# A change to a kernel

A Trainium2 kernel in Tile. Each change is traced through the code before it is run; then its result is given, and at the end why.

## The inputs

From the reference program:

~~~python
D_MODEL = 1024
BATCH = 1
SEQ = 512
DEPTH = 1
CHUNK = 64
EPS = 1e-6
A_HEADS = 8
A_HEAD_DIM = 64
A_WIDTH = A_HEADS * A_HEAD_DIM
KV_RANK = 128
IDX_HEADS = 4
IDX_DIM = 64
TOPK_MAX = 256
Q_BLOCK = 128
S5_WIDTH = 512
S5_GROUP = 16
S5_GROUPS = S5_WIDTH // S5_GROUP
S5_STATE = 64
DT_MIN = 0.001
DT_MAX = 0.1
C_HEADS = 4
C_HEAD_DIM = 128
C_WIDTH = C_HEADS * C_HEAD_DIM
C_CONV = 4
D_FF = 2816
FFN_CONV = 3
N_BRANCH = 3
IN_SPLITS = (A_WIDTH, KV_RANK, IDX_HEADS * IDX_DIM, IDX_DIM, IDX_HEADS,
             S5_WIDTH,
             3 * C_WIDTH, C_WIDTH, C_HEADS, C_HEADS,
             N_BRANCH * D_MODEL)
N_IN = (A_WIDTH + KV_RANK + IDX_HEADS * IDX_DIM + IDX_DIM + IDX_HEADS + S5_WIDTH
        + 3 * C_WIDTH + C_WIDTH + 2 * C_HEADS + N_BRANCH * D_MODEL)
kernel_name = 'hybrid_dsa_s5_gdn_encoder'
_first_inputs = setup_inputs
_narrow_inputs = setup_inputs
~~~

The reference program's inputs, by name, type and shape:

~~~text
x: float32 [1, 512, 1024]
attn_norm_g: float32 [1, 1024]
w_in: float32 [1, 1024, 6604]
kv_norm_g: float32 [1, 128]
w_uk: float32 [1, 128, 8, 64]
w_uv: float32 [1, 128, 8, 64]
w_proj_a: float32 [1, 512, 1024]
s5_a_re: float32 [1, 32, 64]
s5_a_im: float32 [1, 32, 64]
s5_log_dt: float32 [1, 32]
s5_b_re: float32 [1, 32, 64, 16]
s5_b_im: float32 [1, 32, 64, 16]
s5_c_re: float32 [1, 32, 16, 64]
s5_c_im: float32 [1, 32, 16, 64]
s5_d: float32 [1, 512]
w_glu: float32 [1, 512, 512]
w_proj_b: float32 [1, 512, 1024]
gdn_conv_w: float32 [1, 4, 1536]
gdn_a_log: float32 [1, 4]
gdn_dt_bias: float32 [1, 4]
gdn_norm_g: float32 [1, 128]
w_proj_c: float32 [1, 512, 1024]
w_out: float32 [1, 1024, 1024]
ffn_norm_g: float32 [1, 1024]
w_up: float32 [1, 1024, 5632]
ffn_conv_w: float32 [1, 3, 5632]
w_down: float32 [1, 2816, 1024]
final_norm_g: float32 [1024]
~~~

## The kernel

This version passes the check below. Parts that the changes do not touch are left out, as marked.

~~~python
import math
from contextlib import ExitStack
import numpy as np
import concourse.bass as bass
import concourse.tile as tile
from concourse import mybir
from concourse._compat import with_exitstack
F32 = mybir.dt.float32
F32R = mybir.dt.float32r
AF = mybir.ActivationFunctionType
OP = mybir.AluOpType
AX = mybir.AxisListType
PSUM = bass.MemoryType.PSUM
# ... lines 14 to 18 left out
TWO_PI = 2.0 * math.pi
MAGIC = 1.5 * 2.0 ** 23
C1 = 6.28125
C2 = float(np.float32(TWO_PI - C1))
C3 = float(np.float32(TWO_PI - C1 - float(np.float32(TWO_PI - C1))))
PI_F = 3.1415925
E_F = float(np.float32(math.e))
# ... lines 26 to 36 left out
def _bc(ap, axis, n):
    a = ap.unsqueeze(axis)
    shape = list(a.shape)
    shape[axis] = n
    return a.broadcast_to(shape)
def _consts():
    c = np.zeros((128, N_CONST), np.float32)
    def put(name, v):
        a, b = CC[name]
        c[:, a:b] = v
    r = np.arange(128)
    put("ident", np.eye(128))
    put("tri", (r[:, None] <= r[None, :]))
    put("ones", 1.0)
    put("maskd", np.where(r[:, None] > r[None, :], NEG, 0.0))
    k = r // 32
    put("m32", (k[:, None] % 2 == 1) & (k[None, :] == k[:, None] - 1))
    put("cidx", np.broadcast_to(r, (128, 128)))
    sel = np.zeros((128, 4, 128), np.float32)
    for t in range(4):
        for g in range(2):
            for s in range(4):
# ... lines 59 to 71 stand in the diff
        rs[k, k] = 1.0
        rs[32 + k, k] = 1.0
    put("rsel", rs)
    return c
def _layout(inp):
    f = lambda n: np.asarray(inp[n])
    o = {"x": np.ascontiguousarray(f("x")[0])}
    w = f("w_in")[0]
    def tiles(m, nk):
        n = m.shape[1] // 128
        return np.ascontiguousarray(m.reshape(nk, 128, n, 128).transpose(2, 1, 0, 3))
    cols = [(964, 1476), (1476, 3012), (0, 512), (512, 640), (640, 896), (3012, 3524), (3532, 6604)]
    o["w_in"] = np.concatenate([tiles(w[:, a:b], 8) for a, b in cols], 0).reshape(51, 128, 1024)
    ik = np.concatenate([w[:, 896:960], w[:, 960:964], w[:, 3524:3532]], 1)
    o["w_ik"] = np.ascontiguousarray(ik.reshape(8, 128, 76).transpose(1, 0, 2)).reshape(128, 608)
    for n in ("w_proj_a", "w_proj_b", "w_proj_c", "w_glu"):
        m = f(n)[0]
        t = tiles(m, 4)
        nt = t.shape[0]
        o[n] = np.ascontiguousarray(t.reshape(nt // 2, 2, 128, 512).transpose(0, 2, 1, 3)).reshape(nt // 2, 128, 1024)
    o["w_kv"] = np.concatenate([f("w_uk")[0].reshape(128, 512), f("w_uv")[0].reshape(128, 512)], 1)
    m = f("w_out")[0].reshape(4, 2, 128, 2, 512)
    o["w_out"] = np.ascontiguousarray(m.transpose(3, 0, 2, 1, 4)).reshape(2, 4, 128, 1024)
    o["w_up"] = tiles(f("w_up")[0], 8).reshape(44, 128, 1024)
    m = f("w_down")[0].reshape(11, 2, 128, 2, 512)
    o["w_down"] = np.ascontiguousarray(m.transpose(3, 0, 2, 1, 4)).reshape(2, 11, 128, 1024)
    p = np.zeros((128, N_PAR), np.float32)
    def pp(name, v):
        a, b = PP[name]
        p[:, a:b] = v.reshape(128, b - a)
    gp = lambda v: v.reshape(16, 2, 64).transpose(1, 2, 0).reshape(128, 16)
    pp("are", gp(f("s5_a_re")[0]))
# ... lines 104 to 110 stand in the diff
        pp(n, f(k)[0].reshape(16, 2, 16, 64).transpose(1, 3, 0, 2))
    o["par"] = p
    v = np.zeros((128, N_VEC), np.float32)
    def vv(name, x):
        a, b = VV[name]
        v[:, a:b] = x
    vv("ag", f("attn_norm_g")[0].reshape(8, 128).T)
    vv("fg", f("ffn_norm_g")[0].reshape(8, 128).T)
    vv("gconv", f("gdn_conv_w")[0].reshape(48, 128).T)
    vv("kvg", f("kv_norm_g")[0].reshape(1, 128).T)
    vv("gng", f("gdn_norm_g")[0].reshape(1, 128).T)
    vv("dtb", np.broadcast_to(f("gdn_dt_bias")[0], (128, 4)))
    vv("alog", np.broadcast_to(f("gdn_a_log")[0], (128, 4)))
    vv("fconv", f("ffn_conv_w")[0].reshape(132, 128).T)
    o["vec"] = v
    o["fin"] = np.ascontiguousarray(np.broadcast_to(f("final_norm_g"), (128, 1024)))
    o["gain"] = np.ascontiguousarray(np.broadcast_to(f("ffn_norm_g")[0], (128, 1024)))
    o["xt"] = np.ascontiguousarray(f("x")[0].T.reshape(4, 2, 128, 512).transpose(0, 2, 1, 3)).reshape(4, 128, 1024)
# ... lines 129 to 137 left out
KV = 'acc'
OR3 = 'ttgztgzttggtttttggzggttt'
XO = 'w0,t0,w0,t1,w1,t2,t3,x0,x1,x2,x3,w2'
GE = 2
TA = 1
IL = 1
PI = 2
SE = 1
PO = 'tuv'
HK = '0246'
XP = 'w3'
PB = 3
# ... lines 150 to 155 stand in the diff
        "par", "vec", "fin", "const"]
def _weave(chain, fill, rate):
    credit, live = 0.0, True
    for i, _ in enumerate(chain):
        credit += rate(i) if callable(rate) else rate
        while live and credit >= 1.0:
            credit -= 1.0
            live = next(fill, None) is not None
    return fill
def _mix(*gs):
    gs = list(gs)
    while gs:
        for g in list(gs):
            if next(g, None) is None:
                gs.remove(g)
            else:
                yield 1
def _take(g, n):
    for _ in range(n):
        if next(g, None) is None:
            return
        yield 1
def _order(text, gens):
    for c in text:
        if next(gens[c], None) is not None:
            yield 1
def _drain(g):
    for _ in g:
        pass
def _chain(*gs):
    for g in gs:
        yield from g
class _K:
    def __init__(self, ctx, tc, I, out, dbg):
        self.ctx, self.tc, self.nc, self.I, self.out, self.dbg = ctx, tc, tc.nc, I, out, dbg
# ... lines 191 to 196 left out
    def acc(self, tag="acc"):
        t = self.ps.tile([128, 512], F32, tag=tag, name="ps_" + tag, bufs={"acc": 2, "sm": 2, "pt": 3, "po": 1}[tag])
        return t
    def gp(self):
        self.gpi = not self.gpi
        return self.acc("pt" if self.gpi else "sm")
    def mm(self, out, lhsT, rhs, start=True, stop=True):
        return self.nc.tensor.matmul(out, lhsT, rhs, start=start, stop=stop)
    def tr(self, out, in_, n=128, base=0):
        return self.nc.tensor.transpose(out, in_, self.ident[base:base + n, base:base + n])
    def split(self, hi, lo, src, scale=None):
        nc = self.nc
        if scale is None:
            self.lasta = nc.scalar.copy(hi, src)
            self.lastv = nc.vector.tensor_sub(lo, src, hi.bitcast(F32))
        else:
            self.lasta = nc.scalar.activation(hi, src, AF.Identity, scale=scale)
            self.lastv = nc.vector.scalar_tensor_tensor(lo, src, scale, hi.bitcast(F32), OP.mult, OP.subtract)
    def split_pair(self, even, odd, src, scale=1.0):
        nc = self.nc
        a, b = slice(0, 64), slice(64, 128)
        h = self.mp.tile([128, 512], F32R, tag="mt", name="sp_h", bufs=3)
        l = self.mp.tile([128, 512], F32R, tag="mt", name="sp_l", bufs=3)
        nc.scalar.activation(h, src, AF.Identity, scale=scale)
        self.lastv = nc.vector.scalar_tensor_tensor(l, src, scale, h.bitcast(F32), OP.mult, OP.subtract)
# ... lines 222 to 224 left out
    def wload(self, src, n=1024, hl=None):
# ... lines 226 to 229 left out
        if hl is None:
            if self.wx and self.wi % 3 == 0:
                hl = [self.wx.tile([128, 1024], F32R, tag="x" + z, name="w" + z, bufs=1) for z in "hl"]
            else:
                hl = [self.wp.tile([128, 1024], F32R, tag="w" + z, name="w" + z, bufs=self.wb) for z in "hl"]
        h, l = hl
        if self.gpw and GP and self.wi % GP == 0:
            nc.scalar.copy(h[:, :n], w[:, :n])
            nc.gpsimd.tensor_tensor(l[:, :n], w[:, :n], h[:, :n].bitcast(F32), OP.subtract)
# ... lines 239 to 241 left out
    def dense(self, ps, wh, wl, xh, xl, nk, c0=0, cs=128, m=128, t=slice(0, 512)):
# ... lines 243 to 248 left out
    def dense_halves(self, ws, tags):
        pss = [self.acc(g) for g in tags]
        for t in (slice(0, 256), slice(256, 512)):
            for ps, w in zip(pss, ws):
                self.dense(ps, w[0], w[1], self.hh, self.hl, 8, t=t)
        return pss
    def mm3(self, ps, xh, xl, w, t, kk, first, last):
        c, ts_ = slice(kk * 512, kk * 512 + 512), slice(t * 128, t * 128 + 128)
# ... lines 257 to 259 left out
    def tsweep(self, src, n, tail, part, fin):
# ... lines 261 to 266 left out
        for t in range(4):
            with self.tc.issue_after(last) if last else ExitStack():
                for i, w in enumerate(ws):
                    r = part(t, n - tail + i, w)
            if ws:
                last = r.ins
            fin(t)
    def proj(self, i):
        wh, wl = self.wload(self.I["w_in"][i])
        ps = self.acc()
        self.dense(ps, wh, wl, self.hh, self.hl, 8)
        return ps
    def rstd(self, dst, ssq, n, width, extra=1.0):
        nc = self.nc
        t = self.sm.tile([128, 16], F32, tag="rs", name="rs", bufs=4)
        nc.vector.tensor_scalar(t[:, :width], ssq, 1.0 / n, EPS, OP.mult, OP.add)
        self.lastp = nc.gpsimd.tensor_tensor(dst, t[:, :width], self.mhalf[:, :width], OP.pow)
# ... lines 284 to 287 left out
    def norm_in(self, ssq, ident):
        nc = self.nc
        r = self.sm.tile([128, 4], F32, tag="nir", name="nir", bufs=1)
        self.rstd(r, ssq, 1024.0, 4)
        dg = self.mp.tile([128, 512], F32, tag="mt", name="dg", bufs=3)
        nc.vector.tensor_tensor(dg.rearrange("p (a b) -> p a b", a=4), _bc(ident, 1, 4), _bc(r, 2, 128), OP.mult)
        pb = self.acc("sm")
        for t in range(4):
            self.mm(pb[:, t * 128:(t + 1) * 128], self.one, dg[:, t * 128:(t + 1) * 128])
        self.lastr = nc.scalar.copy(self.rB, pb)
    def norm_t(self, x, t, hh, hl, gain, tag):
        nc = self.nc
        c = slice(t * 128, t * 128 + 128)
        ssq = self.sm.tile([128, 1], F32, tag="nsq", name="ssq", bufs=2)
        rst = self.sm.tile([128, 1], F32, tag="nrs", name="rst", bufs=2)
        ht = self.hp.tile([128, 1024], F32, tag="ht", name="ht", bufs=self.htb)
        nc.scalar.activation(ht, x, AF.Square, accum_out=ssq)
        self.rstd(rst, ssq, 1024.0, 1)
        nc.vector.scalar_tensor_tensor(ht, x, rst, gain, OP.mult, OP.mult)
        for k in (0, 4):
            ps = self.acc(tag)
            for i in range(4):
                self.tr(ps[:, i * 128:(i + 1) * 128], ht[:, (k + i) * 128:(k + i + 1) * 128])
            self.split(hh[:, k:k + 4, c], hl[:, k:k + 4, c], ps.rearrange("p (k c) -> p k c", k=4))
    def s5_setup(self):
        nc, p = self.nc, self.par
        tt = nc.vector.tensor_tensor
        P = lambda n: p[:, PP[n][0]:PP[n][1]]
        def st(nm):
            t = self.s5s.tile([128, 16], F32, tag=nm, name="s5_" + nm, bufs=1)
            return t
        ef, dt, mag, ang = st("ef"), st("dt"), st("mag"), st("ang")
        nc.gpsimd.memset(ef, E_F)
        t0, t1 = st("t0"), st("t1")
        def exact_exp(o, x):
            nc.gpsimd.tensor_tensor(o, ef, x, OP.pow)
            nc.vector.scalar_tensor_tensor(t1, x, -(E_F / math.e - 1.0), o, OP.mult, OP.mult)
# ... lines 325 to 327 left out
        kk, r = st("kk"), st("r")
        nc.vector.tensor_scalar(kk, ang, 1.0 / TWO_PI, MAGIC, OP.mult, OP.add)
        nc.vector.tensor_scalar(kk, kk, MAGIC, None, OP.subtract)
# ... lines 331 to 334 left out
        yield 1
        tt(t0, dt, P("are"), OP.mult)
        with self.tc.issue_after(self.lastp.ins):
            exact_exp(mag, t0)
        sn, cs = st("sn"), st("cs")
        with self.tc.issue_after(self.lasta.ins):
            nc.scalar.activation(sn, r, AF.Sin)
        nc.scalar.activation(t1, r, AF.Sin, scale=0.5)
        tt(t1, t1, t1, OP.mult)
        nc.vector.tensor_scalar(cs, t1, -2.0, 1.0, OP.mult, OP.add)
        ar = self.s5s.tile([128, 16, 5], F32, tag="ar", name="s5_ar", bufs=1)
        ai = self.s5s.tile([128, 16, 5], F32, tag="ai", name="s5_ai", bufs=1)
        nc.gpsimd.memset(ar[:, :, 0], 1.0)
        nc.gpsimd.memset(ai[:, :, 0], 0.0)
        tt(ar[:, :, 1], mag, cs, OP.mult)
        tt(ai[:, :, 1], mag, sn, OP.mult)
        def cmul(o, a, b):
            tt(t0, ar[:, :, a], ar[:, :, b], OP.mult)
            tt(t1, ai[:, :, a], ai[:, :, b], OP.mult)
            tt(ar[:, :, o], t0, t1, OP.subtract)
            tt(t0, ar[:, :, a], ai[:, :, b], OP.mult)
            tt(t1, ai[:, :, a], ar[:, :, b], OP.mult)
            tt(ai[:, :, o], t0, t1, OP.add)
# ... lines 358 to 360 left out
        m4 = st("m4")
        tt(m4, mag, mag, OP.mult)
        tt(m4, m4, m4, OP.mult)
        den, nre, fre, fim = st("den"), st("nre"), st("fre"), st("fim")
# ... lines 365 to 368 left out
        nc.vector.tensor_scalar(nre, ar[:, :, 1], 1.0, None, OP.subtract)
        tt(t0, nre, P("are"), OP.mult)
        tt(t1, ai[:, :, 1], P("aim"), OP.mult)
        tt(t0, t0, t1, OP.add)
        tt(fre, t0, den, OP.mult)
        tt(t0, ai[:, :, 1], P("are"), OP.mult)
        tt(t1, nre, P("aim"), OP.mult)
        tt(t0, t0, t1, OP.subtract)
        tt(fim, t0, den, OP.mult)
        ph, fh, fl = st("ph"), st("fh"), st("fl")
        nc.vector.tensor_scalar(ph, r, 4.0 / TWO_PI, None, OP.mult)
        nc.vector.tensor_scalar(kk, ph, MAGIC, MAGIC, OP.add, OP.subtract)
        tt(ph, ph, kk, OP.subtract)
        nc.vector.tensor_scalar(fh, ph, 1.5 * 2.0 ** 11, 1.5 * 2.0 ** 11, OP.add, OP.subtract)
        tt(fl, ph, fh, OP.subtract)
        yield 1
        bb = []
        v3 = lambda n: P(n).rearrange("p (a b) -> p a b", a=16)
        for nm, x, y, op in (("bbr", "bre", "bim", OP.subtract), ("bbi", "bim", "bre", OP.add)):
            b = self.s5s.tile([128, 16, 16], F32, tag=nm, name="s5_" + nm, bufs=1)
            u = self.s5s.tile([128, 16, 16], F32, tag="bu", name="s5_bu", bufs=1)
            tt(b, _bc(fre, 2, 16), v3(x), OP.mult)
            tt(u, _bc(fim, 2, 16), v3(y), OP.mult)
            tt(b, b, u, op)
            bb.append(b)
        cin = v3("cim")
        nc.vector.tensor_scalar(cin, cin, -1.0, None, OP.mult)
        self.s5v = (ar, ai, fh, fl, m4, bb, cin)
        yield 1
    def s5_half(self, hf):
        nc, p, q = self.nc, self.par, self.s5
        tt = nc.vector.tensor_tensor
        P = lambda n: p[:, PP[n][0]:PP[n][1]]
# ... lines 402 to 471 stand in the diff
        for o in (0, 4):
            sl = slice(hf * 8 + o, hf * 8 + o + 4)
            hold = ExitStack()
            if TA:
                for x in self.lasth:
                    hold.enter_context(self.tc.issue_after(x.ins))
            def tbl(nm, tag="tbl", bufs=3):
                t = self.s5e.tile([128, 4, 128], F32, tag=tag, name="s5_" + nm, bufs=bufs)
                return t
            tb, tk, tl = tbl("tb"), tbl("tk"), tbl("tl")
            tt(tb, _bc(fh[:, sl], 2, 128), cb, OP.mult)
            if 't' in PO:
                nc.gpsimd.tensor_tensor(tl, _bc(fl[:, sl], 2, 128), cb, OP.mult)
            elif 'a' in PO:
                for i in range(4):
                    nc.scalar.activation(tl[:, i], self.C("cidx"), AF.Identity, scale=fl[:, sl.start + i:sl.start + i + 1])
            else:
                tt(tl, _bc(fl[:, sl], 2, 128), cb, OP.mult)
            tt(tk, tb, tl, OP.add)
            nc.vector.tensor_scalar(tk, tk, MAGIC, MAGIC, OP.add, OP.subtract)
            tt(tb, tb, tk, OP.subtract)
# ... lines 493 to 495 left out
            nc.scalar.activation(sT, tb, AF.Sin, scale=TWO_PI)
            nc.scalar.activation(cT, tb, AF.Sin, scale=math.pi)
            nc.scalar.activation(cT, cT, AF.Square)
            if 'c' in PO:
                nc.scalar.activation(cT, cT, AF.Identity, scale=-2.0, bias=1.0)
            else:
                nc.vector.tensor_scalar(cT, cT, -2.0, 1.0, OP.mult, OP.add)
            hold.close()
            tabs.append((cT, sT))
            yield 1
        for o in (0, 4):
            self.s5q.append((hf, o, WT, CA, T) + tabs[o // 4] + (m4,))
# ... lines 508 to 546 stand in the diff
            yT.append(t)
            yield 1
        obd = self.dp.tile([128, 4, 512], F32, tag="obd", name="obd", bufs=1)
        for n2 in range(2):
            wh, wl = glu[n2]
            for j in range(2):
                n = n2 * 2 + j
                ps = self.acc("pt")
                for k in range(4):
                    a = slice(j * 512 + k * 128, j * 512 + k * 128 + 128)
                    self.mm(ps, wh[:, a], self.yyh[k], k == 0, False)
                    self.mm(ps, wh[:, a], self.yyl[k], False, False)
                    self.mm(ps, wl[:, a], self.yyh[k], False, k == 3)
                s = self.s5.tile([128, 512], F32, tag="b2", name="s5_gl", bufs=self.nb2)
                nc.scalar.activation(s, ps, AF.Tanh, scale=0.25)
                nc.vector.scalar_tensor_tensor(s, s, 1.0, yT[n], OP.add, OP.mult)
                sv = s.rearrange("p (t c) -> p t c", t=4)
                pv = lambda x: x.rearrange("p (c t) -> p t c", t=4)
                bo = self.s5.tile([128, 512], F32, tag="b2", name="s5_bo", bufs=self.nb2)
                nc.scalar.activation(pv(bo), sv, AF.Identity, scale=0.25)
                nc.sync.dma_start(obd[:, n], bo)
                yield 1
        self.ob = obd
    def s5_state(self, hf, o, WT, CA, T, cosT, sinT, m4):
        nc, q = self.nc, self.s5
        tt = nc.vector.tensor_tensor
        f = lambda a: a.rearrange("p a c -> p (a c)")
        v = lambda x: x.rearrange("p (a c) -> p a c", a=4)
# ... lines 575 to 584 stand in the diff
        nc.gpsimd.memset(v(m4t)[:, :, 0:1], 0.0)
        def nt(nm, tag="b2", bufs=None):
            t = q.tile([128, 512], F32, tag=tag, name="s5_" + nm, bufs=bufs or self.nb2)
            return t
        a, b, c_, d = nt("ra"), nt("rb"), nt("rc"), nt("rd")
        tt(a, pr_, cT, OP.mult)
        tt(b, pi_, sT, OP.mult)
        tt(c_, pi_, cT, OP.mult)
        tt(d, pr_, sT, OP.mult)
        tt(a, a, b, OP.add)
        tt(c_, c_, d, OP.subtract)
        gr, gi = nt("rb"), nt("rd")
        nc.vector.tensor_tensor_scan(gr, m4t, a, 0.0, OP.mult, OP.add)
        nc.vector.tensor_tensor_scan(gi, m4t, c_, 0.0, OP.mult, OP.add)
        sr = q.tile([128, 4, 129], F32, tag="sr", name="s5_sr", bufs=2)
        si = q.tile([128, 4, 129], F32, tag="si", name="s5_si", bufs=2)
        nc.gpsimd.memset(sr[:, :, 0:1], 0.0)
        nc.gpsimd.memset(si[:, :, 0:1], 0.0)
        e, g = nt("ra"), nt("rc")
        tt(e, gr, cT, OP.mult)
        tt(g, gi, sT, OP.mult)
        tt(sr[:, :, 1:129], v(e), v(g), OP.subtract)
        e, g = nt("ra"), nt("rc")
        tt(e, gr, sT, OP.mult)
# ... lines 609 to 638 stand in the diff
        return h, l
    def C(self, n):
        return self.cst[:, CC[n][0] - 128:CC[n][1] - 128]
    def V(self, n):
        return self.vec[:, VV[n][0]:VV[n][1]]
    def index_in(self, xh, xl):
        nc = self.nc
        tt = nc.vector.tensor_tensor
        wh, wl = self.wload(self.I["w_ik"], 608)
        ps = self.acc()
        self.dense(ps[:76], wh, wl, xh, xl, 8, cs=76, m=76)
        ik = self.mp.tile([128, 512], F32, tag="mt", name="ik", bufs=3)
        tt(ik[:76], ps[:76], self.rB[:76], OP.mult)
        nc.scalar.copy(self.ikh[0:64], ik[0:64])
        tt(self.ikl[0:64], ik[0:64], self.ikh[0:64].bitcast(F32), OP.subtract)
        nc.gpsimd.dma_start(self.ikh[64:128], self.ikh[0:64])
        nc.gpsimd.dma_start(self.ikl[64:128], self.ikl[0:64])
        pt = self.acc("sm")
        for t in range(4):
            self.tr(pt[:, t * 12:t * 12 + 12], ik[64:76, t * 128:(t + 1) * 128], 12, 64)
        nc.scalar.copy(self.ab.rearrange("p a b -> p (a b)"), pt[:, :48])
    def gdn_in(self):
# ... lines 661 to 665 left out
        for i in list(range(4, 8)) + list(range(0, 4)) + list(range(8, 12)):
# ... lines 667 to 669 left out
            nc.scalar.activation(a, ps, AF.Identity, scale=w(3))
            raw = self.mp.tile([128, 512], F32, tag="mt", name="g_raw", bufs=3)
            nc.scalar.copy(raw, ps)
# ... lines 673 to 675 left out
            nc.scalar.activation(th, a, AF.Tanh)
            stt(a, th, 1.0, a, OP.add, OP.mult)
            yield 1
    def gdn_z(self):
        nc = self.nc
        self.zs = self.kT
        for h in range(4):
            pz = self.proj(W_Z + h)
            th = self.zs[:, h]
            nc.scalar.activation(th, pz, AF.Tanh, scale=0.5)
            nc.vector.scalar_tensor_tensor(th, th, 1.0, pz, OP.add, OP.mult)
            yield 1
# ... lines 688 to 690 left out
    def gdn_main(self):
        nc = self.nc
        tt = nc.vector.tensor_tensor
        stt = nc.vector.scalar_tensor_tensor
        tsc = nc.vector.tensor_scalar
        def st(nm, w=16):
            t = self.gs.tile([128, w], F32, tag=nm, name="g_" + nm, bufs=1)
            return t
        h4 = lambda x: x.rearrange("p (t h) -> p t h", t=4)
        pre, e, g, bet, lb = st("pre", 32), st("e", 32), st("g"), st("bet"), st("lb")
        tt(h4(pre[:, 0:16]), self.ab[:, :, 4:8], _bc(self.V("dtb"), 1, 4), OP.add)
# ... lines 702 to 706 left out
        stt(lb, pre[:, 16:32], 0.0, e[:, 16:32], OP.min, OP.subtract)
        na = st("na", 4)
        ef = st("ef", 4)
        nc.gpsimd.memset(ef, E_F)
        nc.gpsimd.tensor_tensor(na, ef, self.V("alog"), OP.pow)
        stt(h4(g), h4(g), -1.0, _bc(na, 1, 4), OP.mult, OP.mult)
        nc.scalar.activation(h4(bet), self.ab[:, :, 8:12], AF.Tanh, scale=0.5)
        tsc(bet, bet, 1.0, 0.5, OP.add, OP.mult)
        pg = self.acc("sm")
        self.mm(pg[:, 0:16], self.C("tri"), g)
        self.mm(pg[:, 16:32], self.C("ones"), g)
        gg = st("gg", 32)
        nc.vector.tensor_copy(gg, pg[:, :32])
        gam, gl = gg[:, 0:16], gg[:, 16:32]
        egl = st("egl")
        nc.scalar.activation(egl, gl, AF.Exp)
        yield 1
        ssq = st("ssq", 32)
        k_t = self.g8t("g_ktok")
        for h in range(4):
            for z, src in ((0, self.kT), (1, self.qT)):
                ps = self.gp()
                for t in range(4):
                    c = slice(t * 128, (t + 1) * 128)
                    self.tr(ps[:, c], src[:, h, c])
# ... lines 732 to 734 left out
                for t in range(4):
                    c = slice(t * 128, (t + 1) * 128)
                    jk = self.g2.tile([128, 128], F32, tag="jk", name="g_jk", bufs=2)
                    j = z * 16 + t * 4 + h
                    nc.scalar.activation(jk, ps[:, c], AF.Square, accum_out=ssq[:, j:j + 1])
            yield 1
        lss, col, kds = st("lss", 32), st("col"), st("kds")
        tsc(ssq, ssq, EPS, None, OP.add)
        nc.scalar.activation(lss, ssq, AF.Ln)
        stt(col, lss[:, 0:16], -0.5, gam, OP.mult, OP.subtract)
# ... lines 745 to 748 left out
        tsc(R[:, :, 4:8], R[:, :, 4:8], -0.5 * math.log(128.0), None, OP.add)
        tt(kds, gl, col, OP.add)
        nc.scalar.activation(kds, kds, AF.Exp)
        ps = self.gp()
        for t in range(4):
            self.tr(ps[:8, t * 128:(t + 1) * 128], R[:, t])
        rows = self.g2.tile([128, 1024], F32R, tag="S", name="g_rows", bufs=1)[:, :512]
        nc.vector.tensor_scalar(rows[0:40], self.C("ones")[0:40, 0:1].broadcast_to([40, 512]), 0.0, None, OP.mult)
        nc.scalar.copy(rows[0:8], ps[:8])
        tt(rows[32:40], ps[:8], rows[0:8].bitcast(F32), OP.subtract)
        def rowbc(i):
            p = self.gp()
            self.mm(p, self.rsel[0:40, i:i + 1].broadcast_to([40, 128]), rows[0:40])
# ... lines 762 to 765 left out
        sc = lambda x, h: _bc(h4(x)[:, :, h], 2, 128)
        nd = self.dp.tile([4, 4, 4, 32, 32], F32, tag="nd", name="g_nd", bufs=1)
        for h in range(4):
            t2 = lambda nm: self.g2.tile([128, 512], F32, tag="t2", name="g_" + nm)
            p1, p2 = self.gp(), self.gp()
            for t in range(4):
                c = slice(t * 128, (t + 1) * 128)
# ... lines 773 to 775 left out
            for i, x, y in ((h, self.kT, KB), (4 + h, self.qT, QD)):
                pr = rowbc(i)
                D, er = t2("D"), t2("er")
                tt(v4(D), v4(pr), _bc(self.C("maskd"), 1, 4), OP.add)
                nc.scalar.activation(er, pr, AF.Exp)
                for t in range(4):
                    c = slice(t * 128, (t + 1) * 128)
                    nc.scalar.activation(D[:, c], D[:, c], AF.Exp, bias=col[:, t * 4 + h:t * 4 + h + 1])
                tt(y[:, h], x[:, h], er, OP.mult)
                ds.append(D)
            stt(NT[:, h], p1, -1.0, ds[0], OP.mult, OP.mult)
            for b in range(4):
                s = slice(32 * b, 32 * b + 32)
# ... lines 789 to 791 left out
            ps = self.gp()
            for t in range(4):
                c = slice(t * 128, (t + 1) * 128)
                self.tr(ps[:, c], self.vT[:, h, c])
            tt(v4(vb[:, h]), v4(ps), sc(bet, h), OP.mult)
            yield 1
        nv = nd.rearrange("b h t i j -> (b h t) i j")
        lo, up, h0_, h1_ = slice(0, 64), slice(64, 128), slice(0, 16), slice(16, 32)
        ND = self.g2.tile([128, 2, 16, 16], F32, tag="t2", name="g_ND")
        W = self.g2.tile([128, 1024], F32, tag="S", name="g_W", bufs=1)
# ... lines 802 to 813 left out
        for i in range(1, 16):
            tv = tmp[:, :i * i].rearrange("p (a b) -> p a b", a=i)
            tt(tv, X[:, 0:i, 0:i], _bc(ND[:, 0, 0:i, i], 2, i), OP.mult)
            nc.vector.tensor_reduce(X[:, i, 0:i], tv.rearrange("p j k -> p k j"), AX.X, OP.add)
        nc.vector.tensor_copy(X1[lo], X[lo, :, 0:8])
        nc.scalar.copy(X1[up], X[lo, :, 8:16])
        nc.scalar.copy(X2[lo], X[up])
        nc.scalar.copy(X2[up], X[up])
        t4 = tmp.rearrange("p (i k j) -> p i k j", i=4, k=8)
        for dst, a, b in ((T1, ND[:, 1].rearrange("p j i -> p i j"), X1), (X21, X2, T1)):
            for c in range(0, 16, 4):
                tt(t4, _bc(a[:, c:c + 4], 2, 8), _bc(b.rearrange("p j k -> p k j"), 1, 4), OP.mult)
                nc.vector.tensor_reduce(dst[:, c:c + 4], t4, AX.X, OP.add)
        tr_ = lambda x: x.rearrange("p i k -> p k i")
        nc.scalar.copy(Xa[lo, :, h0_], X[lo])
        nc.scalar.copy(Xa[up, :, h1_], X[up])
        nc.scalar.copy(Ya[lo, :, h0_], tr_(X[lo]))
        nc.scalar.copy(Ya[up, :, h1_], tr_(X[up]))
# ... lines 832 to 842 left out
        for z, F in ((0, XF), (1, YF)):
            nc.gpsimd.memset(F, 0.0)
            for b in range(4):
                s = slice(32 * b, 32 * b + 32)
                nc.sync.dma_start(g16(F)[s, :, s], xd[z][b].rearrange("g i k -> i g k"))
        yield 1
        P1h = lambda: self.g2.tile([128, 512], F32, tag="t2", name="g_P1")
        half = lambda x, z: x.rearrange("p (a z b) -> p a z b", z=2, b=32)[:, :, z]
        for h0 in (0, 2):
            ps = self.acc("sm")
            P1 = [P1h(), P1h()]
            for h in range(2):
                nc.gpsimd.memset(half(P1[h], 1), 0.0)
                for t in range(4):
                    c = slice(t * 128, (t + 1) * 128)
                    o_ = h * 256 + t * 64
                    self.mm(ps[:, o_:o_ + 64], NT[:, h0 + h, c], half(XF[:, h0 + h, c], 0))
            for h in range(2):
                pc = ps[:, h * 256:h * 256 + 256].rearrange("p (t a b) -> p t a b", b=32, t=4)
                tt(half(P1[h], 0).rearrange("p (t a) b -> p t a b", t=4), pc, _bc(half(self.C("m32"), 0), 1, 4), OP.mult)
            for h in range(2):
                pxy = self.acc("sm")
                for t in range(4):
                    c = slice(t * 128, (t + 1) * 128)
# ... lines 867 to 873 left out
            yield 1
        for h in range(4):
            ps = self.acc("sm")
# ... lines 877 to 879 left out
            nc.scalar.copy(P4[64:128, :, 0:64], ps[64:128, 0:256].rearrange("p (t c) -> p t c", t=4))
            py = self.acc("sm")
            for t in range(4):
                self.mm(py[0:64, t * 64:t * 64 + 64], P4[64:128, t, 0:64], Y4[64:128, t, 64:128])
# ... lines 884 to 887 left out
        S = None
        SS = self.g2.tile([128, 2, 512], F32, tag="S", name="g_S", bufs=1)
        hv = lambda x: x.rearrange("p (h d) -> p h d", h=4)
        for t in range(4):
# ... lines 892 to 917 left out
            po = self.acc("sm")
# ... lines 919 to 926 left out
            S = Sn
# ... lines 928 to 993 left out
    def attn_q(self):
        nc = self.nc
        tt = nc.vector.tensor_tensor
        ps = self.proj(W_CKV)
# ... lines 998 to 1000 left out
        pt = self.acc("po")
# ... lines 1002 to 1012 left out
        pt = self.acc("po")
# ... lines 1014 to 1026 left out
    def attn(self):
        nc = self.nc
        tt = nc.vector.tensor_tensor
        ap, masks = self.ap, self.masks
        def rt(nm, n, dt=F32R):
# ... lines 1032 to 1076 left out
        def scores(h, qts):
# ... lines 1078 to 1080 left out
            its, _ = parts(qts)
# ... lines 1082 to 1086 left out
            sm = self.sm.tile([128, 2], F32, tag="sums", name="a_sums", bufs=6)
# ... lines 1088 to 1096 left out
        def flip(p, n):
            pt = self.acc("pt")
# ... lines 1099 to 1103 left out
        def values(j, qts, pTs):
# ... lines 1105 to 1107 left out
            po = self.po
# ... lines 1109 to 1151 left out
    def merge(self, wname, gate0, br, prev=None, dst=None):
# ... lines 1153 to 1155 left out
        for n2 in range(4):
            ph, pl = self.wload(self.I[wname][n2])
            for j in range(2):
# ... lines 1159 to 1161 left out
                if prev:
                    pv = self.g2.tile([128, 512], F32, tag="t2", name="m_b")
# ... lines 1164 to 1177 left out
    def run(self):
        nc, ctx, I = self.nc, self.ctx, self.I
        self.ps = ctx.enter_context(self.pool("ps", bufs=4, space=PSUM))
        cp = ctx.enter_context(self.pool("cp", bufs=1))
        self.sm = ctx.enter_context(self.pool("sm", bufs=2))
# ... lines 1183 to 1192 left out
        self.nb2 = 7
        self.htb = 4
        drain = _drain
        with ExitStack() as mix:
# ... lines 1197 to 1203 left out
            self.hl = hpl.tile([128, 8, 512], F32R, tag="hl", name="hl")
# ... lines 1205 to 1209 left out
            with ExitStack() as s:
# ... lines 1211 to 1220 left out
                self.one = hp.tile([128, 128], F32, tag="one", name="one")
# ... lines 1222 to 1229 left out
                def ld(c):
# ... lines 1231 to 1243 left out
                    elif n == 0:
                        if n not in ws:
                            w = self.wp.tile([128, 1024], F32, tag="w", name="w", bufs=2)
                            hl = [self.wp.tile([128, 1024], F32R, tag="w" + z, name="w" + z, bufs=self.wb) for z in "hl"]
# ... lines 1248 to 1280 left out
                self.ud = self.dp.tile([512, 512], F32, tag="ud", name="s5_ud", bufs=1)
# ... lines 1282 to 1320 left out
            with ExitStack() as s:
# ... lines 1322 to 1370 left out
                self.ms = [self.fp_.tile([128, 4, 512], F32, tag="f" + "hl"[i], name="m_s") for i in range(2)]
# ... lines 1372 to 1382 left out
        self.hl = f2.tile([128, 8, 512], F32R, tag="hl", name="f_hl")
        gf = self.gain()
        with right:
            x1 = []
            for t in range(4):
                xt = x1p.tile([128, 1024], F32, tag="x1_%d" % t, name="x1")
# ... lines 1389 to 1470 left out
def _body(ctx, tc, I, out, dbg=None):
# ... lines 1472 to 1477 left out
    arrays, I = {}, {}
# ... lines 1479 to 1481 left out
        I[name] = nc.dram_tensor("in_%s_dram" % name, a.shape, F32, kind="ExternalInput").ap()
# ... lines 1483 to 1487 left out
~~~

## The check

Each version is built for the chip and then run in the instruction-level simulator with its race detector on. The run must end, and the outputs must be finite and agree with the reference within bounds. A version can fail by a data race, a semaphore race, a deadlock, NaN or inf, wrong values, a read of memory that it has not written, or a refusal by the build. The simulator fills memory that was never written with NaN and refuses most reads of bytes that still belong to an earlier tile. Tile gives a tile its slot at its first write; tiles of one tag take their slots in the order in which the code first writes them, while other ready work may be reordered; a deadlock over slots is found when the kernel is built.

## Change 1, to the kernel above

~~~diff
--- before.py
+++ after.py
@@ -59,13 +59,13 @@
                 j = s + t - 3
                 if j >= 0:
                     for m in range(16):
-                        sel[g * 64 + s * 16 + m, t, g * 64 + j * 16 + m] = 1.0
+                        sel[g * 64 + m * 4 + s, t, g * 64 + m * 4 + j] = 1.0
     put("selt", sel.reshape(128, 512))
     put("eye16", np.broadcast_to(np.eye(16).reshape(1, 256), (128, 256)))
     dm = np.zeros((128, 16), np.float32)
     for g in range(2):
         for m in range(16):
-            dm[g * 64 + 48 + m, m] = 1.0
+            dm[g * 64 + m * 4 + 3, m] = 1.0
     put("dmask", dm)
     rs = np.zeros((128, 16), np.float32)
     for k in range(16):
@@ -104,7 +104,7 @@
     pp("aim", gp(f("s5_a_im")[0]))
     pp("ldt", gp(np.repeat(f("s5_log_dt")[0][:, None], 64, 1)))
     d = f("s5_d")[0].reshape(16, 2, 1, 16)
-    pp("d", np.repeat(d, 4, 2).transpose(1, 2, 3, 0))
+    pp("d", np.repeat(d, 4, 2).transpose(1, 3, 2, 0))
     for n, k in (("bre", "s5_b_re"), ("bim", "s5_b_im")):
         pp(n, f(k)[0].reshape(16, 2, 64, 16).transpose(1, 2, 0, 3))
     for n, k in (("cre", "s5_c_re"), ("cim", "s5_c_im")):
@@ -150,6 +150,7 @@
 RZ = 2.151
 NG = ORD.count('g')
 R_S5 = 1.075
+NBIG = 5
 R_QKV = 0.606
 R_A = 0.562
 _INS = ["x", "xt", "gain", "w_in", "w_ik", "w_proj_a", "w_proj_b", "w_proj_c", "w_glu", "w_kv", "w_out", "w_up", "w_down",
@@ -402,70 +403,54 @@
         v3 = lambda n: P(n).rearrange("p (a b) -> p a b", a=16)
         ar, ai, fh, fl, m4, bb, cin = self.s5v
         sl = slice(hf * 8, hf * 8 + 8)
-        dims = [128, 8, 4, 16]
-        fl2 = lambda e: e.rearrange("p a b c d -> p a (b c d)")
-        def b2t(nm):
+        dims = [128, 8, 16, 4]
+        rows = (slice(0, 64), slice(64, 128))
+        def u2t(nm):
             t = self.s5e.tile(dims, F32, tag="s2", name="s5_" + nm, bufs=2)
             return t
-        def blocks(tag):
-            e = (self.s5e if tag == "b4" else q).tile([128, 8, 2, 4, 16], F32, tag=tag, name="s5_" + tag + "blk", bufs={"b4": 4, "ca": 4, "T": 2}[tag])
-            with self.tc.issue_after(self.lastp.ins):
-                nc.gpsimd.memset(e[0:64, :, 1], 0.0)
-                nc.gpsimd.memset(e[64:128, :, 0], 0.0)
-            return e
-        b4 = lambda a: _bc(a[:, sl], 2, 4)
-        a4 = lambda a: _bc(a[:, sl, 3::-1], 3, 16)
-        es = []
-        for (x1, y1, x2, y2, op) in ((ar, bb[0], ai, bb[1], OP.subtract), (ar, bb[1], ai, bb[0], OP.add)):
-            e = blocks("b4")
-            u1, u2 = b2t("u1"), b2t("u2")
-            tt(u1, a4(x1), b4(y1), OP.mult)
+        b4 = lambda a: _bc(a[:, sl], 3, 4)
+        ms = lambda e: e.rearrange("p a (m s) -> p a m s", m=16)
+        a4 = lambda a: _bc(a[:, sl, 3::-1], 2, 16)
+        E = self.s5e.tile([128, 8, 2, 64], F32, tag="b4", name="s5_b4", bufs=2)
+        for ri, (x1, y1, x2, y2, op) in enumerate(((ar, bb[0], ai, bb[1], OP.subtract), (ar, bb[1], ai, bb[0], OP.add))):
+            e, u2 = ms(E[:, :, ri]), u2t("u2")
+            tt(e, a4(x1), b4(y1), OP.mult)
             (nc.gpsimd.tensor_tensor if 'u' in PO else tt)(u2, a4(x2), b4(y2), OP.mult)
-            for g in range(2):
-                s = slice(g * 64, g * 64 + 64)
-                tt(e[s, :, g], u1[s], u2[s], op)
-            es.append(e)
+            tt(e, e, u2, op)
         cre3 = v3("cre")
         kt = self.acc("sm")
         for i in range(8):
-            ko = kt[:, i * 16:i * 16 + 16]
-            self.mm(ko, fl2(es[0])[:, i], cre3[:, hf * 8 + i], True, False)
-            self.mm(ko, fl2(es[1])[:, i], cin[:, hf * 8 + i], False, True)
-        WT = []
-        for ri in range(2):
-            w = q.tile([128, 8, 128], F32, tag="wt", name="s5_wt", bufs=4)
-            for c in range(2):
-                ps = self.acc("sm")
-                for i in range(4):
-                    self.tr(ps[:, i * 128:(i + 1) * 128], fl2(es[ri])[:, c * 4 + i])
-                nc.scalar.copy(w[:, c * 4:c * 4 + 4].rearrange("p a b -> p (a b)"), ps)
-            WT.append(w)
-        yield 1
-        a4 = lambda a: _bc(a[:, sl, 1:5], 3, 16)
-        CA = []
+            for ri, c3 in ((0, cre3), (1, cin)):
+                for r in rows:
+                    self.mm(kt[r, i * 16:i * 16 + 16], E[r, i, ri], c3[r, hf * 8 + i], ri == 0, ri == 1)
+        big = lambda nm: q.tile([128, 1024], F32, tag="big", name="s5_" + nm, bufs=NBIG)
+        wt = big("wt")
+        WT = wt.rearrange("p (a x) -> p a x", a=8)
+        for c in range(2):
+            ps = self.acc("sm")
+            for i in range(4):
+                self.tr(ps[:, i * 128:(i + 1) * 128], E[:, c * 4 + i].rearrange("p a x -> p (a x)"))
+            nc.scalar.copy(wt[:, c * 512:c * 512 + 512], ps)
+        yield 1
+        a4 = lambda a: _bc(a[:, sl, 1:5], 2, 16)
+        ca = big("ca").rearrange("p (r a x) -> p r a x", r=2, a=8)
         for ri, (y1, y2) in enumerate(((cre3, cin), (cin, cre3))):
-            e = blocks("ca")
-            u1, u2 = b2t("u1"), b2t("u2")
-            tt(u1, a4(ar), b4(y1), OP.mult)
+            e, u2 = ms(ca[:, ri]), u2t("u2")
+            tt(e, a4(ar), b4(y1), OP.mult)
             (nc.gpsimd.tensor_tensor if 'v' in PO else tt)(u2, a4(ai), b4(y2), OP.mult)
-            for g in range(2):
-                s = slice(g * 64, g * 64 + 64)
-                tt(e[s, :, g], u1[s], u2[s], (OP.add, OP.subtract)[ri])
-            CA.append(fl2(e))
+            tt(e, e, u2, (OP.add, OP.subtract)[ri])
+        CA = (ca[:, 0], ca[:, 1])
         yield 1
         ks = self.s5s.tile([128, 8, 16], F32, tag="ks", name="s5_ks", bufs=1)
         u = self.s5s.tile([128, 8, 16], F32, tag="kd", name="s5_kd", bufs=1)
         tt(u, _bc(P("d")[:, sl], 2, 16), _bc(self.C("dmask"), 1, 8), OP.mult)
         tt(ks, kt[:, :128].rearrange("p (a b) -> p a b", a=8), u, OP.add)
-        T = blocks("T")
+        T = q.tile([128, 8, 64], F32, tag="T", name="s5_T", bufs=2)
         selt = self.selt
         ps = self.acc("sm")
         for t in range(4):
             self.mm(ps[:, t * 128:(t + 1) * 128], selt[:, t * 128:(t + 1) * 128], ks.rearrange("p a b -> p (a b)"))
-        pv = ps.rearrange("p (t a b) -> p a t b", t=4, a=8)
-        for g in range(2):
-            s = slice(g * 64, g * 64 + 64)
-            nc.scalar.copy(T[s, :, g], pv[s])
+        nc.scalar.copy(ms(T), ps.rearrange("p (t a b) -> p a b t", t=4, a=8))
         yield 1
         cb = _bc(self.C("cidx"), 1, 4)
         tabs = []
@@ -508,39 +493,38 @@
     def s5_uu(self):
         nc = self.nc
         self.U = []
-        v = self.ud.rearrange("(a g m) (j c) -> g j m a c", g=2, m=16, j=4)
+        v = self.ud.rearrange("(h b m) (j c) -> h (m j) b c", h=2, m=16, j=4)
         for hf in range(2):
-            U = self.s5.tile([128, 8, 128], F32, tag="U", name="s5_U", bufs=2)
-            for g in range(2):
-                for j in range(4):
-                    b = (g * 4 + j) * 16
-                    nc.sync.dma_start(U[b:b + 16], v[g][j][:, hf * 8:hf * 8 + 8])
+            U = self.s5.tile([128, 16, 128], F32, tag="U", name="s5_U", bufs=2)
+            for r in range(2):
+                nc.sync.dma_start(U[r * 64:r * 64 + 64], v[hf])
             self.U.append(U)
         yield 1
     def s5_main(self):
         nc = self.nc
         self.yd = self.dp.tile([512, 512], F32, tag="yd", name="s5_yd", bufs=1)
-        self.yyh, self.yyl, self.s5s_ = [], [], [None] * 4
+        self.yyh, self.yyl = [], []
         self.s5q = []
         for hf in range(2):
             yield from self.s5_half(hf)
-        for st in ("A0", "A1", "B0", "A2", "B1", "A3", "B2", "B3"):
-            qq = self.s5q[int(st[1])]
-            if st[0] == "A":
-                self.s5s_[int(st[1])] = self.s5_state(*qq)
-            else:
-                self.s5_out(*(qq[:5] + self.s5s_[int(st[1])]))
-            yield 1
+        for hf in range(2):
+            S = []
+            for o in range(2):
+                S.append(self.s5_state(*self.s5q[hf * 2 + o]))
+                yield 1
+            yield from self.s5_out(*(self.s5q[hf * 2][:5] + (S,)))
         glu = []
         for n2 in range(2):
-            hl = [self.s5.tile([128, 1024], F32R, tag="wt", name="s5_glw", bufs=4) for _ in range(2)]
+            hl = [self.s5.tile([128, 1024], F32R, tag="big", name="s5_glw", bufs=NBIG) for _ in range(2)]
             self.wload(self.I["w_glu"][n2], hl=hl)
             glu.append(hl)
         yT = []
         for n in range(4):
             t = self.s5.tile([128, 512], F32, tag="b2", name="s5_yT", bufs=self.nb2)
             nc.sync.dma_start(t, self.yd[n * 128:(n + 1) * 128])
-            yy2 = self.s5.tile([128, 2, 512], F32R, tag="ca", name="s5_yhl", bufs=4)
+            if n % 2 == 0:
+                y4 = self.s5.tile([128, 4, 512], F32R, tag="U", name="s5_yhl", bufs=2)
+            yy2 = y4[:, n % 2 * 2:n % 2 * 2 + 2]
             self.split(yy2[:, 0], yy2[:, 1], t)
             self.yyh.append(yy2[:, 0])
             self.yyl.append(yy2[:, 1])
@@ -575,10 +559,12 @@
         qq = hf * 2 + o // 4
         U = self.U[hf]
         pr_, pi_ = self.acc("pt"), self.acc("pt")
+        rows = (slice(0, 64), slice(64, 128))
         for i in range(4):
             c = slice(i * 128, (i + 1) * 128)
-            self.mm(pr_[:, c], WT[0][:, o + i], U[:, o + i])
-            self.mm(pi_[:, c], WT[1][:, o + i], U[:, o + i])
+            for g in range(2):
+                for p_, r in ((pr_, rows[0]), (pi_, rows[1])):
+                    self.mm(p_[rows[g], c], WT[r, o + i, rows[g]], U[r, (o + i) * 2 + g])
         cT, sT = f(cosT), f(sinT)
         m4t = q.tile([128, 512], F32, tag="m4t", name="s5_m4t", bufs=1)
         nc.scalar.copy(v(m4t), _bc(m4[:, qq * 4:qq * 4 + 4], 2, 128))
@@ -609,30 +595,35 @@
         tt(g, gi, cT, OP.mult)
         tt(si[:, :, 1:129], v(e), v(g), OP.add)
         return sr, si
-    def s5_out(self, hf, o, WT, CA, T, sr, si):
+    def s5_out(self, hf, o, WT, CA, T, S):
         nc, q = self.nc, self.s5
         tt = nc.vector.tensor_tensor
-        yv = self.yd.rearrange("(a g m) (t c) -> g t m a c", g=2, m=16, t=4)
-        v = lambda x: x.rearrange("p (a c) -> p a c", a=4)
-        qq = hf * 2 + o // 4
+        yv = self.yd.rearrange("(h b a g m) (t c) -> h g a (m t) b c", h=2, a=2, g=2, m=16, t=4)
         U = self.U[hf]
-        py = self.acc("po")
-        for i in range(4):
-            c = slice(i * 128, (i + 1) * 128)
-            self.mm(py[:, c], T[:, o + i].rearrange("p g t m -> p (g t m)"), U[:, o + i], True, False)
-            self.mm(py[:, c], CA[0][:, o + i], sr[:, i, 0:128], False, False)
-            self.mm(py[:, c], CA[1][:, o + i], si[:, i, 0:128], False, True)
-        s = q.tile([128, 512], F32, tag="b2", name="s5_gs", bufs=self.nb2)
-        yy = q.tile([128, 512], F32, tag="b2", name="s5_yy", bufs=self.nb2)
-        nc.scalar.activation(s, py, AF.Square)
-        nc.vector.tensor_scalar(s, s, 0.044715, 1.0, OP.mult, OP.add)
-        tt(s, s, py, OP.mult)
-        nc.scalar.activation(s, s, AF.Tanh, scale=math.sqrt(2.0 / math.pi))
-        nc.vector.scalar_tensor_tensor(yy, s, 1.0, py, OP.add, OP.mult)
+        rows = (slice(0, 64), slice(64, 128))
+        py = (self.acc("po"), self.acc("pt"))
+        for i in range(0, 8, 2):
+            (sr, si), k = S[i // 4], i % 4
+            for z in range(3):
+                for a2 in range(2):
+                    for g in range(2):
+                        r = rows[g]
+                        w = (T, CA[0], CA[1])[z][r, i + a2]
+                        x = (U[r, (i + a2) * 2 + g], sr[r, k + a2, 0:128], si[r, k + a2, 0:128])[z]
+                        self.mm(py[g][rows[a2], i * 64:i * 64 + 128], w, x, z == 0 and i == 0, z == 2 and i == 6)
+        yield 1
         for g in range(2):
-            for t in range(4):
-                b = (g * 4 + t) * 16
-                nc.sync.dma_start(yv[g][t][:, qq * 4:qq * 4 + 4], v(yy)[b:b + 16])
+            s = q.tile([128, 512], F32, tag="b2", name="s5_gs", bufs=self.nb2)
+            yy = q.tile([128, 512], F32, tag="b2", name="s5_yy", bufs=self.nb2)
+            nc.scalar.activation(s, py[g], AF.Square)
+            nc.vector.tensor_scalar(s, s, 0.044715, 1.0, OP.mult, OP.add)
+            tt(s, s, py[g], OP.mult)
+            nc.scalar.activation(s, s, AF.Tanh, scale=math.sqrt(2.0 / math.pi))
+            nc.vector.scalar_tensor_tensor(yy, s, 1.0, py[g], OP.add, OP.mult)
+            for a2 in range(2):
+                nc.sync.dma_start(yv[hf][g][a2], yy[rows[a2]].rearrange("p (b c) -> p b c", b=4))
+            if g == 0:
+                yield 1
     def br(self, pool):
         h = pool.tile([128, 4, 512], F32R, tag="brh", name="brh", bufs=1)
         l = pool.tile([128, 4, 512], F32R, tag="brl", name="brl", bufs=1)
~~~

### Trace

1. The hunks, in order:
- `selt`, `dmask`: partition order changes from (g,s,m) to (g,m,s). `d` is transposed `(1, 3, 2, 0)`.
- `NBIG = 5`: slots of the new tag "big".
- `s5_half`: the zero-padded blocks and their memsets go. `E` is [128,8,2,64] on "b4", bufs 2. `kt` (PSUM "sm") is written by K=64 matmuls. `wt` and `ca` move to "big". `T` is [128,8,64].
- `s5_uu`: `U` becomes [128,16,128], loaded by two DMAs with the same source.
- `s5_main`: the order is state, state, out per half. `glu` weights go to "big", `y4` to "U".
- `s5_state`: K=64, M=64 matmuls into `pr_`, `pi_` ("pt").
- `s5_out`: `py` is one "po" and one "pt" tile, with one `start` per partition half and a new `yv` view.

2. Do the layouts agree in `s5_half`?
- `a4` is [128,8,4] unsqueezed at axis 2, and `b4` is [128,8,16] unsqueezed at axis 3. Both give [128,8,16,4] = (a,m,s), matching `ms(E[:, :, ri])`, three free dims.
- `kt[r, i*16:i*16+16] = E[r,i,ri].T @ c3[r, hf*8+i]` puts group g on partitions g·64+m·4+s.
- `d` after the repeat is (a,g,s,m), so `(1,3,2,0)` gives (g,m,s,a). `dm[g * 64 + m * 4 + 3, m]` picks s=3.
- `sel` maps (g,m,s) to (g,m,j).
- `ps` columns are (t,a,b); the copy `"p a b t"` into `ms(T)` makes the columns of `T` (m',t). `ca` uses `1:5` in the same last place, so its columns are also (m',t).
- Both values of ri fill all of `E` and `ca` before any read, so the removed memsets leave no hole. They carried only the `issue_after(self.lastp.ins)` ordering edge.

3. Are `WT` and `U` indexed correctly?
- The transpose of `E[:, c*4+i]`, [128,(ri,m,s)], gives partitions (ri,m,s) and columns (g,n). So `WT[rows[0]]` is the real part, `WT[rows[1]]` the imaginary part, and `rows[g]` selects the group's 64 columns.
- The row of `ud` was a·32+g·16+m and is now h·256+b·16+m, so b = (a mod 8)·2+g, which is `(o + i) * 2 + g`. The last value is o=4, i=3, g=1: 15 < 16.
- `(m j)` merges, since m steps 512 = 4·128.
- `for r in range(2)` writes both partition halves of `U`, so lhsT and rhs start on the same partition in every matmul.

4. `s5_out` by hand.
- i=0: `S[0]`, k=0, columns 0:128. i=2: `S[0]`, k=2, 128:256. i=4: `S[1]`, k=0, 256:384. i=6: `S[1]`, k=2, 384:512, with k+a2=3 and U index 15.
- `py[g][rows[a2]]` holds pair a = i+a2 on partitions (m',t).
- `yv` has row h·256+b·64+a·32+g·16+m. With b=i/2 this is (h·8+i+a2)·32+g·16+m, the old row. `(m t)` merges.
- The eight DMAs cover 8×64×512 elements, all of `yd`, before the `yT` loads.

5. Does `z == 0 and i == 0` give correct sums? The Trainium skill (PSUM — Partial Sum Buffer) states that `first_mm` clears the bits of the whole bank on the quadrants written, that a later matmul overwrites where bits are clear, and that matmuls complete in program order.
- For each `py[g]`, a2=0 clears quadrants 0–1 and a2=1 clears quadrants 2–3, so neither clear touches the other's sums.
- At i=0, z=1 and z=2 add. At i=2, 4, 6, z=0 finds clear bits on fresh columns and overwrites, then z=1 and z=2 add.
- In `kt` each group (i,r) gets its ri=1 matmul before the next `start` on those quadrants, and a clear leaves data intact.
- `pr_` and `pi_` use single matmuls that cover all 128×512 elements. The accumulation is sound.

6. Can two row tiles write one bank together?
- `s5_state`: `(pr_, rows[0]), (pi_, rows[1])` gives each row tile its own live tile.
- `s5_out`: `r = rows[g]` goes with `py[g]`, again one bank per row tile.
- `kt` differs: `for r in rows` issues row tile 0 and row tile 64 back to back into one bank, ordered by the queue only.
- The Trainium skill (PSUM — Partial Sum Buffer) quotes the vendor guide that different row tiles cannot use one bank at the same time. Its measured error is for one bank × quadrant, and it gives the quadrant as the unit of collision between engines.
- `kt[r, ...]` ties the output partitions to the row tile: 0:64 is quadrants 0–1, 64:128 is quadrants 2–3. No quadrant is shared, which closes the measured form. The stricter whole-bank reading stays open as a risk.

7. Slots of "big", 5 × 4 KiB. First writes are wt0, ca0, wt1, ca1, then glu h0, l0, h1, l1.
- h0 takes the fifth slot. l0, h1 and l1 take the slots of wt0, ca0 and wt1, freed by states 0–1, out 0 and states 2–3.
- None of those steps reads `glu`. The peak is ca1 plus four, which is 5.

8. Other tags.
- "U": both `y4` tiles are 4·512·4 = 8192 B, equal to 16·128·4. They are first written after loads of `yd`, which follow the last matmuls that read `U`.
- "sr"/"si", bufs 2: state 2 waits for the matmuls of out 0, which need only states 0 and 1.
- "s2": one `u2` is live at a time. "b4" and "T": two tiles, two slots.
- "pt", bufs 3: `py[1]` of half 0 plus `pr_`, `pi_` of state 2 is 3. `py[1]` of half 1 comes after both pairs are read.
- `py[0]` and `py[1]` now live across yields. Their readers need only "b2" slots (two each of 7), so another generator's "po" or "pt" tile waits a finite time.
- The yield count stays 8 = 2·(2+2), so the weave is unshifted. The interleaving lines in `run` are left out.

9. Space per partition. In pool `s5` the changed tags took wt 16 + ca 16 + T 8 + U 8 = 48 KiB and now take big 20 + T 4 + U 16 = 40 KiB. "b4" falls from 16 to 8 KiB. PSUM tags keep their 2+2+3+1 = 8 banks.

10. Legality.
- GpSimd's `u2` products touch SBUF only.
- `tt(e, e, u2, op)` has both inputs at partition 0 and is exactly in place.
- `tt(s, s, py[g], ...)` has one PSUM input.
- The new matmul operands are F32, starting at partitions 0 or 64 for row and column, allowed tile positions according to the Trainium skill (TensorE: Matmul & The Clock Gate).
- The DMA sources `yy[rows[a2]]` keep partitions in dim 0.

11. Weighing. Index maps, coverage, accumulation bits, slots and space all close on printed lines, and no fault is certain. The riskiest new access is the pair of row-tile writes into the bank of `kt`. It is closed by `kt[r, i * 16:i * 16 + 16]`, which keeps them on disjoint quadrants; a whole-bank check would report it as a race. Second comes a slot cycle from holding `py` across yields in the unseen weave. The version is expected to pass.

Verdict before the run: it passes the check (chance of passing: 64 in 100).

### Result

The version passed the check. It also gave the right result on a Trainium2 chip.

## Why change 1 passed

A near version failed with a data race:

~~~text
PsumBankConflict: PSUM bank conflict (core 0): PE WRITE(ps_sm_566) and the earlier PE WRITE(ps_sm_566) both use PSUM bank 2, partitions 64-95, and nothing orders them: the earlier instruction is PE instruction #211 and engine PE is only synchronized with PE instructions through #176. PSUM collision: two Tensor Engine matmuls from different row tiles (stationary operands at SBUF partitions 64 and 0, tiling mode 64x64) write the same PSUM bank quadrant (partitions 64-127 and 64-127) without ordering. The PE array runs different row tiles of one tiling mode concurrently; on trn2 this is NRT error 1004 (PSUM_COLLISION) at 4 or more fp32 columns per matmul and silently wrong sums at 1-2 columns.
[cut]
~~~

From that version to this one (the hunks that bear on the fault; 6 others are left out):

~~~diff
--- before.py
+++ after.py
@@ -411,42 +410,35 @@
             return t
         b4 = lambda a: _bc(a[:, sl], 3, 4)
+        ms = lambda e: e.rearrange("p a (m s) -> p a m s", m=16)
         a4 = lambda a: _bc(a[:, sl, 3::-1], 2, 16)
-        es = []
-        for (x1, y1, x2, y2, op) in ((ar, bb[0], ai, bb[1], OP.subtract), (ar, bb[1], ai, bb[0], OP.add)):
-            e = self.s5e.tile(dims, F32, tag="b4", name="s5_b4", bufs=4)
-            u2 = u2t("u2")
+        E = self.s5e.tile([128, 8, 2, 64], F32, tag="b4", name="s5_b4", bufs=2)
+        for ri, (x1, y1, x2, y2, op) in enumerate(((ar, bb[0], ai, bb[1], OP.subtract), (ar, bb[1], ai, bb[0], OP.add))):
+            e, u2 = ms(E[:, :, ri]), u2t("u2")
             tt(e, a4(x1), b4(y1), OP.mult)
             (nc.gpsimd.tensor_tensor if 'u' in PO else tt)(u2, a4(x2), b4(y2), OP.mult)
             tt(e, e, u2, op)
-            es.append(e.rearrange("p a m s -> p a (m s)"))
         cre3 = v3("cre")
         kt = self.acc("sm")
-        for i in range(0, 8, 2):
-            for e, c3 in ((es[0], cre3), (es[1], cin)):
-                for k, (a2, g) in enumerate(((0, 0), (1, 1), (1, 0), (0, 1))):
-                    ko = kt[rows[a2], i * 16 + g * 16:i * 16 + g * 16 + 16]
-                    self.mm(ko, e[rows[g], i + a2], c3[rows[g], hf * 8 + i + a2], c3 is cre3 and i == 0 and k < 2,
-                            c3 is cin and i == 6 and k > 1)
+        for i in range(8):
+            for ri, c3 in ((0, cre3), (1, cin)):
+                for r in rows:
+                    self.mm(kt[r, i * 16:i * 16 + 16], E[r, i, ri], c3[r, hf * 8 + i], ri == 0, ri == 1)
         big = lambda nm: q.tile([128, 1024], F32, tag="big", name="s5_" + nm, bufs=NBIG)
         wt = big("wt")
-        WT = []
-        for ri in range(2):
-            w = wt[:, ri * 512:ri * 512 + 512]
+        WT = wt.rearrange("p (a x) -> p a x", a=8)
+        for c in range(2):
             ps = self.acc("sm")
             for i in range(4):
-                self.tr(ps[:, i * 128:(i + 1) * 128], es[ri][:, 2 * i:2 * i + 2].rearrange("p a x -> p (a x)"))
-            nc.scalar.copy(w, ps)
-            WT.append(w.rearrange("p (a x) -> p a x", a=4))
+                self.tr(ps[:, i * 128:(i + 1) * 128], E[:, c * 4 + i].rearrange("p a x -> p (a x)"))
+            nc.scalar.copy(wt[:, c * 512:c * 512 + 512], ps)
         yield 1
         a4 = lambda a: _bc(a[:, sl, 1:5], 2, 16)
-        CA = []
-        ca = big("ca")
+        ca = big("ca").rearrange("p (r a x) -> p r a x", r=2, a=8)
         for ri, (y1, y2) in enumerate(((cre3, cin), (cin, cre3))):
-            e = ca[:, ri * 512:ri * 512 + 512].rearrange("p (a m s) -> p a m s", a=8, m=16)
-            u2 = u2t("u2")
+            e, u2 = ms(ca[:, ri]), u2t("u2")
             tt(e, a4(ar), b4(y1), OP.mult)
             (nc.gpsimd.tensor_tensor if 'v' in PO else tt)(u2, a4(ai), b4(y2), OP.mult)
             tt(e, e, u2, (OP.add, OP.subtract)[ri])
-            CA.append(e.rearrange("p a m s -> p a (m s)"))
+        CA = (ca[:, 0], ca[:, 1])
         yield 1
         ks = self.s5s.tile([128, 8, 16], F32, tag="ks", name="s5_ks", bufs=1)
@@ -533,5 +523,7 @@
             t = self.s5.tile([128, 512], F32, tag="b2", name="s5_yT", bufs=self.nb2)
             nc.sync.dma_start(t, self.yd[n * 128:(n + 1) * 128])
-            yy2 = self.s5.tile([128, 2, 512], F32R, tag=("big", "U")[n // 2], name="s5_yhl", bufs=(NBIG, 2)[n // 2])
+            if n % 2 == 0:
+                y4 = self.s5.tile([128, 4, 512], F32R, tag="U", name="s5_yhl", bufs=2)
+            yy2 = y4[:, n % 2 * 2:n % 2 * 2 + 2]
             self.split(yy2[:, 0], yy2[:, 1], t)
             self.yyh.append(yy2[:, 0])
@@ -569,9 +561,9 @@
         pr_, pi_ = self.acc("pt"), self.acc("pt")
         rows = (slice(0, 64), slice(64, 128))
-        for i in (0, 2):
-            for p_, w in ((pr_, WT[0]), (pi_, WT[1])):
-                for a2, g in ((0, 0), (1, 1), (0, 1), (1, 0)):
-                    c = slice((i + a2) * 128, (i + a2 + 1) * 128)
-                    self.mm(p_[rows[g], c], w[rows[a2], (o + i) // 2, rows[g]], U[rows[a2], o + i + g])
+        for i in range(4):
+            c = slice(i * 128, (i + 1) * 128)
+            for g in range(2):
+                for p_, r in ((pr_, rows[0]), (pi_, rows[1])):
+                    self.mm(p_[rows[g], c], WT[r, o + i, rows[g]], U[r, (o + i) * 2 + g])
         cT, sT = f(cosT), f(sinT)
         m4t = q.tile([128, 512], F32, tag="m4t", name="s5_m4t", bufs=1)
~~~

The exposed place is the new K=64 matmuls from two row tiles. The rule comes from the message: two matmuls from different row tiles of one tiling mode must not write one bank quadrant unordered. The Trainium skill (PSUM — Partial Sum Buffer) reports the same measured collision per bank × quadrant. Its vendor quote is stricter and names the whole bank.

In `s5_half`, `self.mm(kt[r, i * 16:i * 16 + 16], E[r, i, ri], ...)` uses one `r` for the stationary operand and for the output. Row tile 0 writes only partitions 0–63 and row tile 64 only 64–127. In `s5_state`, `(pr_, rows[0]), (pi_, rows[1])` gives each row tile its own tile. In `s5_out`, `r = rows[g]` goes with `py[g]`. The earlier passing kernel used K=128 on zero-padded blocks and had no row tiles here.

The near version wrote `ko = kt[rows[a2], ...]` from `e[rows[g], i + a2]` in the order `(0, 0), (1, 1), (1, 0), (0, 1)`. There (1,1) and then (1,0) write partitions 64–127 from operands at partitions 64 and 0. This is likely the pair in the message, which names `ps_sm_566`, partitions 64-127 twice, and mode 64x64. Its `s5_state` mixes row tiles in each of `pr_` and `pi_` the same way, but the message shown names an "sm" tile, not those "pt" tiles; its `s5_out` is not printed.

The trace in hindsight. Step 6 decided it: it tied `kt[r, ...]` to quadrants 0–1 and 2–3 and found one tile per row tile in `s5_state` and `s5_out`. 

The whole-bank doubt is settled for the checker, whose message speaks of a bank quadrant. The chip run gave the right result with two row tiles sharing the bank of `kt`. The slot-cycle doubt from holding `py` across yields is settled by the build and the finished run. Step 8 rested on left-out lines of `run` for the finite wait on "po" and "pt". Step 9's bank total took the printed `bufs` table.

To carry over. When K=128 matmuls are split into K=64 row tiles, list for each PSUM tile the pairs (stationary start partition, output partitions). Check that no quadrant of a bank is written from two row tiles of one tiling mode with only queue order between them.
